# In-place operand combinations in the Winograd right-hand form builder, under the late-phase tile budgets

A Trainium2 kernel in Tile, reviewed for correctness before it was run.

## The reference

~~~python
import jax, jax.numpy as jnp
from jax import lax
import numpy as np
D_MODEL = 1024
BATCH = 1
SEQ = 1024
DEPTH = 1
CHUNK = 64
CONV_WIDTH = D_MODEL
CONV_GROUPS = 16
CONV_K = 3
LRU_WIDTH = D_MODEL
LRU_HEADS = 16
LRU_HEAD_DIM = LRU_WIDTH // LRU_HEADS
LRU_CONV_K = 4
LRU_C = 8.0
D_FF = ((-(-8 * D_MODEL // 3)) + 255) // 256 * 256
RMS_EPS = 1e-6
IN_WIDTHS = (CONV_WIDTH, CONV_WIDTH, CONV_WIDTH, LRU_WIDTH, LRU_WIDTH, D_MODEL, D_MODEL)
IN_TOTAL = sum(IN_WIDTHS)
SPLIT_POINTS = tuple(int(v) for v in np.cumsum(IN_WIDTHS)[:-1])
kernel_name = "hybrid_shortconv_rglru_gated_merge"
def rmsnorm(x, g):
    xf = x.astype(jnp.float32)
    var = jnp.mean(xf * xf, axis=-1, keepdims=True)
    return (xf * lax.rsqrt(var + RMS_EPS) * g.astype(jnp.float32)).astype(x.dtype)
def causal_depthwise_conv(x, w, b=None):
    K = w.shape[0]
    S = x.shape[1]
    xp = jnp.pad(x, ((0, 0), (K - 1, 0), (0, 0)))
    y = xp[:, 0:S] * w[0]
    for k in range(1, K):
        y = y + xp[:, k:k + S] * w[k]
    if b is not None:
        y = y + b
    return y
def rg_lru(x, w_a, b_a, w_x, b_x, lam):
    Bsz, S, W = x.shape
    f32 = jnp.float32
    xf = x.astype(f32)
    xh = xf.reshape(Bsz, S, LRU_HEADS, LRU_HEAD_DIM)
    r = jax.nn.sigmoid(jnp.einsum('bshd,hde->bshe', xh, w_a.astype(f32)).reshape(Bsz, S, W) + b_a.astype(f32))
    i = jax.nn.sigmoid(jnp.einsum('bshd,hde->bshe', xh, w_x.astype(f32)).reshape(Bsz, S, W) + b_x.astype(f32))
    log_a = -LRU_C * r * jax.nn.softplus(-lam.astype(f32))
    a = jnp.exp(log_a)
    b = jnp.sqrt(-jnp.expm1(2.0 * log_a)) * (i * xf)
    n_chunks = S // CHUNK
    a_c = a.reshape(Bsz, n_chunks, CHUNK, W)
    b_c = b.reshape(Bsz, n_chunks, CHUNK, W)
    def combine(left, right):
        a_l, b_l = left
        a_r, b_r = right
        return a_l * a_r, a_r * b_l + b_r
    a_cum, h_loc = lax.associative_scan(combine, (a_c, b_c), axis=2)
    def step(h_prev, inp):
        a_cum_k, h_loc_k = inp
        h = h_loc_k + a_cum_k * h_prev[:, None, :]
        return h[:, -1], h
    h0 = jnp.zeros((Bsz, W), f32)
    _, hs = lax.scan(step, h0, (jnp.moveaxis(a_cum, 1, 0), jnp.moveaxis(h_loc, 1, 0)))
    return jnp.moveaxis(hs, 0, 1).reshape(Bsz, S, W).astype(x.dtype)
def setup_inputs(seed: int = 0) -> dict:
    key = jax.random.key(seed)
    ks = jax.random.split(key, 24)
    f32 = jnp.float32
    nrm = lambda k, shape, fan_in: jax.random.normal(k, shape, f32) * (fan_in ** -0.5)
    x = jax.random.normal(ks[0], (BATCH, SEQ, D_MODEL), f32)
    ln1_g = 1.0 + 0.02 * jax.random.normal(ks[1], (DEPTH, D_MODEL), f32)
    w_in = nrm(ks[2], (DEPTH, D_MODEL, IN_TOTAL), D_MODEL)
    conv_a_w = nrm(ks[3], (DEPTH, CONV_K, CONV_WIDTH), CONV_K)
    conv_b_w = nrm(ks[4], (DEPTH, LRU_CONV_K, LRU_WIDTH), LRU_CONV_K)
    conv_b_b = 0.02 * jax.random.normal(ks[5], (DEPTH, LRU_WIDTH), f32)
    lru_wa = nrm(ks[6], (DEPTH, LRU_HEADS, LRU_HEAD_DIM, LRU_HEAD_DIM), LRU_HEAD_DIM)
    lru_ba = 0.02 * jax.random.normal(ks[7], (DEPTH, LRU_WIDTH), f32)
    lru_wx = nrm(ks[8], (DEPTH, LRU_HEADS, LRU_HEAD_DIM, LRU_HEAD_DIM), LRU_HEAD_DIM)
    lru_bx = 0.02 * jax.random.normal(ks[9], (DEPTH, LRU_WIDTH), f32)
    u = jax.random.uniform(ks[10], (DEPTH, LRU_WIDTH), f32, 0.9, 0.999)
    s = u ** (1.0 / LRU_C)
    lru_lambda = jnp.log(s) - jnp.log1p(-s)
    w_out_a = nrm(ks[11], (DEPTH, CONV_WIDTH, D_MODEL), CONV_WIDTH)
    w_out_b = nrm(ks[12], (DEPTH, LRU_WIDTH, D_MODEL), LRU_WIDTH)
    gate_bias = 0.02 * jax.random.normal(ks[13], (DEPTH, 2, D_MODEL), f32)
    w_o = nrm(ks[14], (DEPTH, D_MODEL, D_MODEL), D_MODEL)
    ln2_g = 1.0 + 0.02 * jax.random.normal(ks[15], (DEPTH, D_MODEL), f32)
    w_ffn_gate = nrm(ks[16], (DEPTH, D_MODEL, D_FF), D_MODEL)
    w_ffn_up = nrm(ks[17], (DEPTH, D_MODEL, D_FF), D_MODEL)
    w_ffn_down = nrm(ks[18], (DEPTH, D_FF, D_MODEL), D_FF)
    final_g = 1.0 + 0.02 * jax.random.normal(ks[19], (D_MODEL,), f32)
    return {"x": x, "ln1_g": ln1_g, "w_in": w_in, "conv_a_w": conv_a_w,
            "conv_b_w": conv_b_w, "conv_b_b": conv_b_b, "lru_wa": lru_wa,
            "lru_ba": lru_ba, "lru_wx": lru_wx, "lru_bx": lru_bx,
            "lru_lambda": lru_lambda, "w_out_a": w_out_a, "w_out_b": w_out_b,
            "gate_bias": gate_bias, "w_o": w_o, "ln2_g": ln2_g,
            "w_ffn_gate": w_ffn_gate, "w_ffn_up": w_ffn_up,
            "w_ffn_down": w_ffn_down, "final_g": final_g}
def reference(x, ln1_g, w_in, conv_a_w, conv_b_w, conv_b_b, lru_wa, lru_ba,
              lru_wx, lru_bx, lru_lambda, w_out_a, w_out_b, gate_bias, w_o,
              ln2_g, w_ffn_gate, w_ffn_up, w_ffn_down, final_g):
    for l in range(DEPTH):
        h = rmsnorm(x, ln1_g[l])
        proj = h @ w_in[l]
        b_a, c_a, x_a, x_b, g_b, gate_a_logit, gate_b_logit = jnp.split(proj, SPLIT_POINTS, axis=-1)
        y_a = b_a * causal_depthwise_conv(c_a * x_a, conv_a_w[l])
        u_b = causal_depthwise_conv(x_b, conv_b_w[l], conv_b_b[l])
        y_b = rg_lru(u_b, lru_wa[l], lru_ba[l], lru_wx[l], lru_bx[l], lru_lambda[l])
        y_b = y_b * jax.nn.gelu(g_b)
        merged = (jax.nn.sigmoid(gate_a_logit + gate_bias[l, 0]) * (y_a @ w_out_a[l])
                  + jax.nn.sigmoid(gate_b_logit + gate_bias[l, 1]) * (y_b @ w_out_b[l]))
        x = x + merged @ w_o[l]
        h = rmsnorm(x, ln2_g[l])
        x = x + (jax.nn.silu(h @ w_ffn_gate[l]) * (h @ w_ffn_up[l])) @ w_ffn_down[l]
    return rmsnorm(x, final_g)
_drawn_inputs = setup_inputs
def setup_inputs(seed=0):
    import zlib
    import numpy as np
    out = dict(_drawn_inputs(seed))
    spreads = {}
    factors = {'ln1_g': 2.743,
     'lru_ba': 59.662,
     'lru_bx': 54.703,
     'gate_bias': 8.0,
     'ln2_g': 12.072,
     'final_g': 8.047,
     'conv_b_b': 4.791}
    for name, (base, spread) in spreads.items():
        noise = np.random.default_rng([zlib.crc32(name.encode()), seed]).standard_normal(out[name].shape)
        drawn = base * np.exp(spread * noise) if base else spread * noise
        out[name] = __import__('jax').numpy.asarray(drawn.astype(out[name].dtype))
    for name, factor in factors.items():
        out[name] = (out[name] * factor).astype(out[name].dtype)
    return out
~~~

## The kernel before

This version deadlocked:

~~~text
DeadlockException: Deadlock detected!
Tile ld834_5165 (needed by I-5167, InstDMACopy from kernel.py::523) is waiting for a slot of tag 'v' of pool 'vp' (bufs=2); all of that tag's slots are held by ld814_5026, ld815_5027.
Tile t2758_4677 (needed by I-4678, InstTensorTensor from kernel.py::130) is waiting for a slot of tag 'sum' of pool 'sb' (bufs=3); all of that tag's slots are held by s751_4646, t2754_4667, t2756_4672.
Tile raw741_4600 (needed by I-4601, InstDMACopy from kernel.py::185) is waiting for a slot of tag 'raw' of pool 'sb' (bufs=6); all of that tag's slots are held by raw712_4443, raw713_4445, raw714_4447, raw738_4594, raw739_4596, raw740_4598.
If the tiles on a line above must be live at the same time, raise bufs= for their tag or give some of them another tag.
  line 793, in kernel: with tile.TileContext(nc) as tc:
~~~

~~~python
from collections import deque
from contextlib import ExitStack
import concourse.bass as bass
import concourse.tile as tile
from concourse import mybir
from concourse._compat import with_exitstack
F32 = mybir.dt.float32
F32R = mybir.dt.float32r
AF = mybir.ActivationFunctionType
ALU = mybir.AluOpType
P = 128
T = 1024
D = 1024
KT = D // P
HN = 512
H0, H1 = slice(0, HN), slice(HN, T)
NFF = 22
EPS = 1e-6
NF, NW, NRAW, NSUM, NS, NT = 28, 6, 6, 3, 5, 10
LEAD = 5
GROUPS = ((0, 3), (3, 3), (6, 4))
LAST = 20
PIECES = ((0, 512, (1, 4)), (512, 256, (1, 4, 6)), (768, 256, (1, 4, 6)))
FIN_AT, FIN_N = 2, 1
V_CA, V_CB, V_CBB, V_BA, V_BX, V_LAM = 0, 24, 56, 64, 72, 80
V_GA, V_GB, V_G1, V_G2, V_GF = 88, 96, 104, 112, 120
NV = 128
PRODS = {
    "P1": ("A11", "B11", "a", True),
    "P5": ("S1", "T1", "c", True),
    "P6": ("S2", "T2", "b", False),
    "P2": ("A12", "B21", "a", False),
    "P7": ("S3", "T3", "b", False),
    "P4": ("A22", "T4", "b", False),
    "P3": ("S4", "B22", "c", False),
}
FORMS = ("B11", "T1", "T2", "B21", "T3", "T4", "B22")
@with_exitstack
def trunk(ctx: ExitStack, tc: tile.TileContext, xT, w_first, w_std, w_in, w_ob, w_oa, w_o, w_gu, wd0, wd1, wd2, w_dl,
          lru, vec, out):
    nc = tc.nc
    cp = ctx.enter_context(tc.tile_pool(name="cp", bufs=1))
    sb = ctx.enter_context(tc.tile_pool(name="sb", bufs=1))
    dr = ctx.enter_context(tc.tile_pool(name="dr", bufs=1, space=bass.MemoryType.DRAM))
    pp = ctx.enter_context(tc.tile_pool(name="pp", bufs=2, space=bass.MemoryType.PSUM))
    cnt = [0]
    def nm(s):
        cnt[0] += 1
        return f"{s}{cnt[0]}"
    def form(s):
        return sb.tile([P, 2, HN], F32R, tag="f", name=nm(s), bufs=NF)
    def wide(s, dt=F32):
        return sb.tile([P, T], dt, tag="f", name=nm(s), bufs=NF)
    def wtile(s):
        return sb.tile([P, 2, HN], F32R, tag="w", name=nm(s), bufs=NW)
    def raw_t(s):
        return sb.tile([P, HN], F32, tag="raw", name=nm(s), bufs=NRAW)
    def sum_t(s, dt=F32):
        return sb.tile([P, HN], dt, tag="sum", name=nm(s), bufs=NSUM)
    pool = {"s": tc.tile_pool(name="lp", bufs=1)}
    pool["now"] = pool["s"].__enter__()
    def second_pool():
        tick(1000)
        pool["s"].__exit__(None, None, None)
        pool["now"] = ctx.enter_context(tc.tile_pool(name="vp", bufs=1))
        pool["late"] = True
    def half(s, dt=F32):
        if "late" in pool:
            return sum_t(s, dt)
        return pool["now"].tile([P, HN], dt, tag="s", name=nm(s), bufs=NS)
    def late_t(s):
        return pool["now"].tile([P, T], F32, tag="v", name=nm(s), bufs=2)
    def tt(s):
        return sb.tile([P, T], F32, tag="t", name=nm(s), bufs=NT)
    def bank(tag):
        return pp.tile([P, HN], F32, tag=tag, name=nm("ps" + tag), bufs=2)
    sc = cp.tile([P, NV], F32, name="sc")
    nc.gpsimd.dma_start(sc, vec)
    ones_r = cp.tile([P, P], F32R, name="ones_r")
    nc.vector.memset(ones_r.bitcast(F32), 1.0)
    epst = cp.tile([P, 1], F32, name="epst")
    nc.vector.memset(epst, EPS)
    def col(base, c):
        return sc[:, base + c : base + c + 1]
    def split(src, hi, lo):
        nc.scalar.activation(hi, src, AF.Copy)
        nc.vector.tensor_sub(lo, src, hi.bitcast(F32))
    def split_w(src, s, n=HN):
        w = wtile(s)
        split(src, w[:, 0, :n], w[:, 1, :n])
        return w
    def mm(o, l, r, start, stop):
        nc.tensor.matmul(o, lhsT=l, rhs=r, start=start, stop=stop, skip_group_check=True)
    def sum_split(S, banks, tile_of):
        for h, b in zip((H0, H1), banks):
            hi, lo = tile_of("shi"), tile_of("slo")
            split(S[:, h], hi, lo)
            for i, s in enumerate((lo, hi)):
                mm(b, ones_r, s, i == 0, i == 1)
    def rstd(pst, R, v, y):
        n = pst.shape[-1]
        if n > 256:
            nc.scalar.activation(y, pst, AF.Ln, scale=1.0 / D, bias=epst[:, 0:1])
            nc.scalar.activation(y, y, AF.Exp, scale=-0.5)
        else:
            nc.scalar.activation(y, pst, AF.Sqrt, scale=1.0 / D, bias=epst[:, 0:1])
        nc.vector.tensor_scalar(v, pst, 1.0 / D, EPS, op0=ALU.mult, op1=ALU.add)
        if n <= 256:
            nc.vector.reciprocal(y, y)
        nc.vector.tensor_mul(v, v, y)
        nc.vector.scalar_tensor_tensor(v, v, -0.5, y, op0=ALU.mult, op1=ALU.mult)
        nc.vector.scalar_tensor_tensor(R, v, 1.5, y, op0=ALU.add, op1=ALU.mult)
    def form_steps(y, F, qs):
        def keep(n, q, src):
            f = form(n.lower())
            split(src, f[:, 0, :], f[:, 1, :])
            F[n][q] = f
        def b11(q):
            a, b = y[2 * q], y[2 * q + 1]
            keep("B11", q, a[:, H0])
            nc.vector.tensor_sub(a[:, H0], a[:, H0], a[:, H1])
        ts = {}
        def b21(q):
            b = y[2 * q + 1]
            keep("B21", q, b[:, H0])
            nc.vector.tensor_sub(b[:, H0], b[:, H0], ts[q])
        def t2(q):
            a, b = y[2 * q], y[2 * q + 1]
            t = half("t2")
            nc.vector.tensor_add(t, b[:, H1], a[:, H0])
            keep("T2", q, t)
            ts[q] = t
        def t1(q):
            keep("T1", q, y[2 * q][:, H0])
        def t3(q):
            a, b = y[2 * q], y[2 * q + 1]
            nc.vector.tensor_sub(a[:, H1], a[:, H1], b[:, H1])
            keep("T3", q, a[:, H1])
        def t4(q):
            keep("T4", q, y[2 * q + 1][:, H0])
        def b22(q):
            keep("B22", q, y[2 * q + 1][:, H1])
        return [[lambda q=q, f=f: f(q) for q in qs] for f in (b11, t1, t2, b21, t3, t4, b22)]
    seq = []
    class Pair:
        def __init__(self, w, F, nk, ev, c11=None):
            self.w, self.F, self.nk, self.ev, self.c11 = w, F, nk, ev, c11
            self.wf = {}
            self.raw = None
            self.classic = False
            self.banks = {}
            self.before, self.after = {}, {}
    def add_stage(pairs, late=False):
        for i, p in enumerate(pairs):
            plist.append(p)
            full = [(p, x, 0, p.nk) for x in ("P1", "P5", "P6", "P2", "P7")]
            prev = add_stage.prev
            end = [] if prev is None else [(prev, x, 0, prev.nk) for x in ("P4", "P3")]
            if late and i < 2:
                p.classic = True
                part = [(p, x, 0, p.nk - 1) for x in ("P1", "P5", "P6")]
                if i == 0:
                    seq.extend(part[:2] + end[:1] + part[2:] + end[1:])
                else:
                    seq.extend(part)
                    for o in pairs[:2]:
                        seq.extend((o, x, o.nk - 1, o.nk) for x in ("P1", "P5", "P6"))
                    a, b = ([(o, x, 0, o.nk) for x in ("P2", "P7")] for o in pairs[:2])
                    seq.extend(a + b[:1] + end + b[1:])
            elif end:
                seq.extend(full[:2] + end[:1] + full[2:3] + end[1:] + full[3:])
            else:
                seq.extend(full)
            add_stage.prev = p
    add_stage.prev = None
    plist = []
    def end_stages():
        seq.extend((add_stage.prev, x, 0, add_stage.prev.nk) for x in ("P4", "P3"))
    def load_w(p):
        if p.raw is not None:
            return
        p.raw, p.sums = {}, {}
        for n, i in (("A11", 0), ("A22", 3), ("A21", 2), ("A12", 1)):
            p.raw[n] = raw_t("raw")
            nc.sync.dma_start(p.raw[n][:, : p.nk * P], p.w[:, i].rearrange("p k m -> p (k m)"))
    def left_form(p, x):
        n = PRODS[x][0]
        if n in p.wf:
            return
        c = p.nk * P
        load_w(p)
        if n == "A11" and p is not plist[-1]:
            load_w(plist[plist.index(p) + 1])
        r, s = p.raw, p.sums
        def add(t, a, b):
            nc.vector.tensor_add(t[:, :c], a[:, :c], b[:, :c])
            s[n] = t
        if n == "S1":
            add(sum_t("s"), r["A21"], r["A22"])
        if n == "S2":
            add(s["S1"], s["S1"], r["A11"])
        if n == "S4":
            add(s["S2"], s["S2"], r["A12"])
        if n == "S3":
            add(sum_t("s"), r["A11"], r["A21"])
        p.wf[n] = split_w((s[n] if n in s else r[n])[:, :c], "w" + n.lower(), c)
    bg = deque()
    def tick(n=1):
        for _ in range(n):
            if bg:
                bg.popleft()()
    def product(p, x, k0, k1):
        wn, bn, tag, opens = PRODS[x]
        if tag not in p.banks:
            p.banks[tag] = bank(tag)
        b, w = p.banks[tag], p.wf[wn]
        for k in range(k0, k1):
            f = p.F[bn][k]
            for n, (i, j) in enumerate(((1, 0), (0, 1), (0, 0))):
                mm(b, w[:, i, k * P : (k + 1) * P], f[:, j, :],
                   (opens or p.classic and x == "P6") and k == 0 and n == 0, k == p.nk - 1 and n == 2)
    def evacuate(p, x):
        b = p.banks
        if x == "P1":
            p.t = tt("ca"), tt("cb")
            if p.classic:
                nc.scalar.activation(p.t[1][:, H0], b["a"], AF.Copy)
            else:
                b["b"] = bank("b")
                nc.scalar.activation(b["b"], b["a"], AF.Copy, scale=-1.0)
        t0, t1 = p.t
        if x == "P5" and not p.classic:
            nc.scalar.activation(t1[:, H1], b["c"], AF.Copy)
        if x == "P6":
            if p.classic:
                nc.vector.tensor_sub(t0[:, H1], b["b"], t1[:, H0])
            else:
                nc.scalar.activation(t0[:, H1], b["b"], AF.Copy)
        if x == "P2":
            if p.c11:
                p.c11(0, t0[:, H0], b["a"])
            else:
                nc.scalar.activation(t0[:, H0], b["a"], AF.Copy)
        if x == "P7":
            if p.classic:
                nc.vector.tensor_sub(t1[:, H1], b["b"], t1[:, H0])
                nc.vector.tensor_sub(t1[:, H1], t1[:, H1], b["c"])
            else:
                nc.vector.tensor_sub(t1[:, H1], b["b"], t1[:, H1])
        if x == "P4":
            if p.classic:
                nc.vector.tensor_sub(t1[:, H0], b["b"], t1[:, H0])
            elif p.c11:
                p.c11(1, t1[:, H0], b["b"])
            else:
                nc.scalar.activation(t1[:, H0], b["b"], AF.Copy)
        if x == "P3":
            nc.vector.tensor_sub(t0[:, H1], b["c"], t0[:, H1])
            p.ev(t0, t1)
    def new_forms(nk=4):
        return {n: [None] * nk for n in FORMS}
    def at_last(pair, y, F, qs):
        early = 2 if len(qs) < len(F["B11"]) else 4
        for i, group in enumerate(form_steps(y, F, qs)):
            x = ("P5", "P5", "P2" if early == 2 else "P6", "P2", "P7", "P4", "P3")[i]
            if i < 2:
                group, rest = group[:early], group[early:]
                pair.after.setdefault("P2", []).extend(rest)
            pair.after.setdefault(x, []).extend(group)
    dsa = [dr.tile([P, T], F32, name=f"dsa{c}") for c in range(KT)]
    dsb = [dr.tile([P, T], F32, name=f"dsb{c}") for c in range(KT)]
    dya = [dr.tile([P, T], F32, name=f"dya{c}") for c in range(KT)]
    dyb = [dr.tile([P, T], F32, name=f"dyb{c}") for c in range(KT)]
    dmb = [dr.tile([P, T], F32, name=f"dmb{c}") for c in range(KT)]
    dx2 = [dr.tile([P, T], F32, name=f"dx2{c}") for c in range(KT)]
    dmi = [dr.tile([P, T], F32, name=f"dmi{c}") for c in range(NFF)]
    lam = sc[:, V_LAM : V_LAM + 8]
    sp = cp.tile([P, 8], F32, name="sp")
    e1 = cp.tile([P, 8], F32, name="e1")
    e2 = cp.tile([P, 8], F32, name="e2")
    e3 = cp.tile([P, 8], F32, name="e3")
    cpos = cp.tile([P, 8], F32, name="cpos")
    cneg = cp.tile([P, 8], F32, name="cneg")
    def softplus():
        nc.scalar.activation(e1, lam, AF.Abs)
        nc.scalar.activation(e1, e1, AF.Exp, scale=-1.0)
        nc.gpsimd.tensor_scalar(e2, e1, 2.0, None, op0=ALU.add)
        nc.vector.reciprocal(e2, e2)
        nc.gpsimd.tensor_mul(e1, e1, e2)
        nc.gpsimd.tensor_mul(e2, e1, e1)
        nc.gpsimd.tensor_scalar(e3, e2, 2.0 / 17, 2.0 / 15, op0=ALU.mult, op1=ALU.add)
        for d in (13, 11, 9, 7, 5, 3, 1):
            nc.gpsimd.tensor_mul(e3, e3, e2)
            nc.gpsimd.tensor_scalar(e3, e3, 2.0 / d, None, op0=ALU.add)
        nc.gpsimd.tensor_mul(e3, e3, e1)
        nc.gpsimd.tensor_scalar(sp, lam, -1.0, 0.0, op0=ALU.mult, op1=ALU.max)
        nc.gpsimd.tensor_add(sp, sp, e3)
        nc.gpsimd.tensor_scalar(cpos, sp, 8.0, None, op0=ALU.mult)
        nc.gpsimd.tensor_scalar(cneg, sp, -8.0, None, op0=ALU.mult)
    def conv_taps(u, src, base, nk, which=None):
        for k in which or range(nk - 1):
            sh = nk - 1 - k
            nc.vector.scalar_tensor_tensor(
                u[:, sh:], src[:, : T - sh], base(k), u[:, sh:], op0=ALU.mult, op1=ALU.add
            )
    hs = [None] * KT
    def lru_steps(c, xb):
        st = {}
        def conv():
            u = tt("u")
            st["u"] = u
            nc.scalar.activation(u, xb, AF.Identity, scale=col(V_CB + 24, c), bias=col(V_CBB, c))
            conv_taps(u, xb, lambda k: col(V_CB + 8 * k, c), 4, (0,))
        def conv2():
            conv_taps(st["u"], xb, lambda k: col(V_CB + 8 * k, c), 4, (1, 2))
        def weights():
            r = raw_t("lraw")
            nc.sync.dma_start(r[:, : 2 * P], lru[c].rearrange("p g m -> p (g m)"))
            w = pool["now"].tile([P, 2, 2 * P], F32R, tag="lw", name=nm("lw"), bufs=1)
            split(r[:, : 2 * P], w[:, 0], w[:, 1])
            st["w"] = w[:, 0], w[:, 1]
        def gates(h):
            u = st["u"]
            if h is H0:
                weights()
            hi, lo = half("uh", F32R), half("ul", F32R)
            split(u[:, h], hi, lo)
            whi, wlo = st["w"]
            bs = bank("x"), bank("x")
            for g, b in enumerate(bs):
                gs = slice(g * P, (g + 1) * P)
                for n, (l, r) in enumerate(((wlo, hi), (whi, lo), (whi, hi))):
                    mm(b, l[:, gs], r, n == 0, n == 2)
            r, i = half("r"), half("i")
            nc.scalar.activation(r, bs[0], AF.Sigmoid, bias=col(V_BA, c))
            nc.scalar.activation(i, bs[1], AF.Sigmoid, bias=col(V_BX, c))
            st["r"], st["i"] = r, i
        def decay(h):
            r = st["r"]
            a, w = half("aa"), half("w")
            nc.scalar.activation(a, r, AF.Exp, scale=cneg[:, c : c + 1])
            nc.scalar.activation(r, r, AF.Tanh, scale=cpos[:, c : c + 1])
            nc.scalar.activation(w, a, AF.Square)
            nc.gpsimd.tensor_mul(st["i"], st["i"], st["u"][:, h])
            nc.vector.scalar_tensor_tensor(w, w, 1.0, r, op0=ALU.add, op1=ALU.mult)
            nc.scalar.activation(w, w, AF.Sqrt)
            st["a"], st["b"] = a, w
        def scan(h):
            u, a, w = st["u"], st["a"], st["b"]
            nc.vector.tensor_mul(w, w, st["i"])
            init = 0.0 if h is H0 else u[:, HN - 1 : HN]
            nc.vector.tensor_tensor_scan(u[:, h], a, w, init, op0=ALU.mult, op1=ALU.add)
            if h is H1:
                hs[c] = u
        return [conv, conv2, lambda: gates(H0), lambda: decay(H0), lambda: scan(H0),
                lambda: gates(H1), lambda: decay(H1), lambda: scan(H1)]
    def ev_xb(q):
        def f(t0, t1):
            for c, t in ((2 * q, t0), (2 * q + 1, t1)):
                bg.extend(lru_steps(c, t))
        return f
    def ev_g(q):
        def f(t0, t1):
            for t in (t0, t1):
                nc.scalar.activation(t[:, H1], t[:, H1], AF.Gelu_apprx_tanh)
            def step(c, t):
                nc.vector.tensor_mul(t, t, hs[c])
                nc.gpsimd.dma_start(dyb[c], t)
            bg.extend(lambda c=c, t=t: step(c, t) for c, t in ((2 * q, t0), (2 * q + 1, t1)))
        return f
    def gate_done(c, t, base, dst):
        nc.scalar.activation(t, t, AF.Sigmoid, bias=col(base, c))
        nc.gpsimd.dma_start(dst[c], t)
    def ev_gate(q, base, dst):
        def f(t0, t1):
            for i, t in enumerate((t0, t1)):
                nc.scalar.activation(t[:, H1], t[:, H1], AF.Sigmoid, bias=col(base, 2 * q + i))
                nc.gpsimd.dma_start(dst[2 * q + i], t)
        return f
    def c11_act(func, base=None, q=0):
        def f(i, dst, src):
            if base is None:
                nc.scalar.activation(dst, src, func)
            else:
                nc.scalar.activation(dst, src, func, bias=col(base, 2 * q + i))
        return f
    cx = {}
    def ev_c(q):
        def f(t0, t1):
            cx[q] = t0, t1
        return f
    def ev_x(q):
        def f(t0, t1):
            def step(i, t):
                c, s = 2 * q + i, cx[q][i]
                nc.vector.tensor_mul(s, s, t)
                nc.scalar.activation(t, s, AF.Copy, scale=col(V_CA + 16, c))
            def step2(i, t):
                conv_taps(t, cx[q][i], lambda k: col(V_CA + 8 * k, 2 * q + i), 3)
                if i == 1:
                    cx[q] = t0, t1
            for i, t in enumerate((t0, t1)):
                bg.append(lambda i=i, t=t: step(i, t))
                bg.append(lambda i=i, t=t: step2(i, t))
        return f
    def ev_b(q):
        def f(t0, t1):
            def step(i, t):
                nc.vector.tensor_mul(t, t, cx[q][i])
                nc.gpsimd.dma_start(dya[2 * q + i], t)
            bg.extend(lambda i=i, t=t: step(i, t) for i, t in enumerate((t0, t1)))
        return f
    xs, wfs, h1 = [], [], []
    std = [[bank(t), bank(t)] for t in "abc"]
    sums = [bank("x"), bank("x")]
    for _ in range(10):
        nc.tensor.matmul(sums[0][:, :P], lhsT=ones_r, rhs=ones_r, start=True, stop=True)
    raws = []
    def load_first(k):
        x = tt("x")
        src = xT[k * P : (k + 1) * P, :]
        r = raw_t("raw")
        if k == 0:
            nc.sync.dma_start(x[:, H0], src[:, H0])
            nc.scalar.dma_start(r[:, : 3 * P], w_first[k])
            nc.sync.dma_start(x[:, H1], src[:, H1])
        else:
            nc.sync.dma_start(r[:, : 3 * P], w_first[k])
            nc.sync.dma_start(x, src)
        xs.append(x)
        raws.append(r)
    def std_mm(k, w, cols, banks):
        hi, lo = h1[k]
        for h, b in zip((H0, H1), banks):
            for n, (l, r) in enumerate(((1, hi), (0, lo), (0, hi))):
                r2 = r if n != 1 else lo
                mm(b, w[:, l, cols], (hi, lo, hi)[n][:, h], k == 0 and n == 0, k == KT - 1 and n == 2)
    LAG = 2
    S = wide("S")
    def first_mm(k):
        for n in range(3):
            std_mm(k, wfs[k], slice(n * P, (n + 1) * P), std[n])
    load_first(0)
    load_first(1)
    R = wide("R")
    for k in range(KT):
        if k + 2 < KT:
            load_first(k + 2)
        x = xs[k]
        wfs.append(split_w(raws[k][:, : 3 * P], "wf", 3 * P))
        hi, lo = wide("h", F32R), wide("h", F32R)
        for hh in ((H0, H1) if k == 0 else (slice(0, T),)):
            nc.scalar.activation(hi[:, hh], x[:, hh], AF.Copy, scale=col(V_G1, k))
            nc.vector.scalar_tensor_tensor(
                lo[:, hh], x[:, hh], col(V_G1, k), hi[:, hh].bitcast(F32), op0=ALU.mult, op1=ALU.subtract
            )
        h1.append((hi, lo))
        if k == 0:
            nc.scalar.activation(S, x, AF.Square)
        else:
            sq = wide("sq")
            nc.scalar.activation(sq, x, AF.Square)
            nc.vector.tensor_add(S, S, sq)
        if k == KT - 1:
            sum_split(S, sums, lambda s: wide(s, F32R)[:, :HN])
            for h, b in zip((H0, H1), sums):
                rstd(b, R[:, h], wide("v")[:, :HN], wide("y")[:, :HN])
        if k >= LAG:
            first_mm(k - LAG)
    for k in range(KT - LAG, KT):
        first_mm(k)
    F1 = new_forms()
    for k in range(KT):
        nc.vector.scalar_tensor_tensor(xs[k], xs[k], col(V_G1, k), R, op0=ALU.mult, op1=ALU.mult)
    steps = form_steps(xs, F1, range(4))
    def std_out(c, banks):
        g = wide("sg")
        for h, b in zip((H0, H1), banks):
            nc.vector.tensor_mul(g[:, h], b, R[:, h])
        gate_done(c, g, V_GA, dsa)
    last = [bank("x"), bank("x")]
    for i in range(2):
        r = raw_t("raw")
        nc.sync.dma_start(r, w_std[:, 4 * i : 4 * i + 4].rearrange("p k m -> p (k m)"))
        w = split_w(r, "ws")
        for k in range(4 * i, 4 * i + 4):
            std_mm(k, w, slice((k % 4) * P, (k % 4 + 1) * P), last)
    for c in range(3):
        std_out(c, std[c])
    std_out(3, last)
    softplus()
    pairs = []
    n_in = [0]
    def proj(ev, c11=None):
        pairs.append(Pair(w_in[n_in[0]], F1, 4, ev, c11))
        n_in[0] += 1
    for q in range(4):
        proj(ev_xb(q))
        proj(ev_c(q))
        proj(ev_x(q))
        proj(ev_b(q))
        proj(ev_g(q), c11_act(AF.Gelu_apprx_tanh))
    for q in range(2, 4):
        proj(ev_gate(q, V_GA, dsa), c11_act(AF.Sigmoid, V_GA, q))
    for q in range(4):
        proj(ev_gate(q, V_GB, dsb), c11_act(AF.Sigmoid, V_GB, q))
    add_stage(pairs)
    first_pair = pairs[0]
    def loads_before(pair, x, src, n0, n1, into):
        def f():
            for c in range(n0, n1):
                t = tt("y")
                nc.gpsimd.dma_start(t, src[c])
                into[c - n0] = t
        pair.before.setdefault(x, []).append(f)
    F2, y2 = new_forms(), [None] * KT
    pairs[-3].before.setdefault("P1", []).append(second_pool)
    loads_before(pairs[-2], "P7", dyb, 0, KT, y2)
    pairs[-1].before.setdefault("P1", []).append(lambda: at_last(pairs[-1], y2, F2, range(4)))
    def loaded(src, c0):
        ts = late_t("ld"), late_t("ld")
        for i, t in enumerate(ts):
            nc.gpsimd.dma_start(t, src[c0 + i])
        return ts
    def ev_ob(q):
        def f(t0, t1):
            for i, (t, s) in enumerate(zip((t0, t1), loaded(dsb, 2 * q))):
                nc.vector.tensor_mul(t, t, s)
                nc.gpsimd.dma_start(dmb[2 * q + i], t)
        return f
    pb = [Pair(w_ob[q], F2, 4, ev_ob(q)) for q in range(4)]
    add_stage(pb)
    F3, y3 = new_forms(), [None] * KT
    loads_before(pb[-2], "P7", dya, 0, KT, y3)
    pb[-1].before.setdefault("P1", []).append(lambda: at_last(pb[-1], y3, F3, range(4)))
    mg = [None] * KT
    F4 = new_forms()
    def ev_oa(q):
        def f(t0, t1):
            s = loaded(dsa, 2 * q)
            for i, t in enumerate((t0, t1)):
                nc.vector.tensor_mul(t, t, s[i])
            s = loaded(dmb, 2 * q)
            for i, t in enumerate((t0, t1)):
                nc.vector.tensor_add(t, t, s[i])
                mg[2 * q + i] = t
            if q == 3:
                for group in form_steps(mg, F4, (3,)):
                    for g in group:
                        g()
        return f
    pa_ = [Pair(w_oa[q], F3, 4, ev_oa(q)) for q in range(4)]
    add_stage(pa_)
    pa_[-1].before.setdefault("P1", []).append(lambda: at_last(pa_[-1], mg, F4, range(3)))
    F5, h2, S2 = new_forms(), [None] * KT, {}
    def ev_o(q):
        def f(t0, t1):
            xs_ = loaded([xT[m * P : (m + 1) * P, :] for m in range(KT)], 2 * q)
            for i, (t, x) in enumerate(zip((t0, t1), xs_)):
                m = 2 * q + i
                nc.vector.tensor_add(x, x, t)
                nc.scalar.activation(t, x, AF.Copy, scale=col(V_G2, m))
                h2[m] = t
                nc.gpsimd.dma_start(dx2[m], x)
                if m == 0:
                    S2[0] = pool["now"].tile([P, T], F32, name="S2")
                for h in (H0, H1):
                    if m == 0:
                        nc.scalar.activation(S2[0][:, h], x[:, h], AF.Square)
                    else:
                        sq = sum_t("sq")
                        nc.scalar.activation(sq, x[:, h], AF.Square)
                        nc.vector.tensor_add(S2[0][:, h], S2[0][:, h], sq)
            if q == 3:
                for group in form_steps(h2, F5, (3,)):
                    for g in group:
                        g()
        return f
    po = [Pair(w_o[q], F4, 4, ev_o(q)) for q in range(4)]
    add_stage(po, late=True)
    po[-1].before.setdefault("P1", []).append(lambda: at_last(po[-1], h2, F5, range(3)))
    gs = {}
    def norm2():
        banks = [bank("x"), bank("x")]
        sum_split(S2[0], banks, lambda s: sum_t(s, F32R))
        for h, b in zip((H0, H1), banks):
            rstd(b, S2[0][:, h], sum_t("v"), sum_t("y"))
    def mul_r(eng, t):
        for h in (H0, H1):
            eng.tensor_mul(t[:, h], t[:, h], S2[0][:, h])
    def ev_fg(i):
        def f(t0, t1):
            for t in (t0, t1):
                mul_r(nc.vector, t)
                nc.scalar.activation(t, t, AF.Silu)
                mul_r(nc.vector, t)
            gs[0] = t0, t1
        return f
    def ev_fu(i):
        def f(t0, t1):
            for n, t in enumerate((t0, t1)):
                nc.vector.tensor_mul(t, t, gs[0][n])
                nc.gpsimd.dma_start(dmi[2 * i + n], t)
        return f
    pf = []
    for i in range(NFF // 2):
        pf.append(Pair(w_gu[2 * i], F5, 4, ev_fg(i)))
        pf.append(Pair(w_gu[2 * i + 1], F5, 4, ev_fu(i)))
    add_stage(pf, late=True)
    pf[1].after.setdefault("P6", []).append(norm2)
    x2 = [None] * KT
    prev = pf
    pds = []
    for gi, ((q0, n), w) in enumerate(zip(GROUPS, (wd0, wd1, wd2))):
        F, y = new_forms(n), [None] * (2 * n)
        def ev_d(q, gi=gi):
            def f(t0, t1):
                for i, (t, s) in enumerate(zip((t0, t1), loaded(dx2, 2 * q))):
                    m = 2 * q + i
                    nc.vector.tensor_add(t, t, s)
                    if gi < len(GROUPS) - 1:
                        nc.gpsimd.dma_start(dx2[m], t)
                    else:
                        x2[m] = t
            return f
        loads_before(prev[-2], "P7", dmi, 2 * q0, 2 * (q0 + n), y)
        prev[-1].before.setdefault("P1", []).append(
            lambda p=prev[-1], y=y, F=F, n=n: at_last(p, y, F, range(n)))
        pds.append([Pair(w[q], F, n, ev_d(q)) for q in range(4)])
        add_stage(pds[-1])
        prev = pds[-1]
    end_stages()
    for group in steps[:2]:
        for g in group:
            g()
    order = [(p, x) for p, x, k0, k1 in seq]
    wi = [0]
    def feed(upto):
        while wi[0] < min(upto, len(order)):
            left_form(*order[wi[0]])
            wi[0] += 1
    feed(2)
    for group in steps[2:]:
        for g in group:
            g()
    feed(LEAD + 1)
    for i, (p, x, k0, k1) in enumerate(seq):
        if k0 == 0:
            for f in p.before.pop(x, ()):
                f()
        product(p, x, k0, k1)
        if k1 == p.nk:
            evacuate(p, x)
        feed(i + 2 + LEAD)
        if k1 == p.nk:
            for f in p.after.pop(x, ()):
                f()
        tick(1)
    NL = NFF - LAST
    mids = []
    for j in range(LAST, NFF):
        t = tt("ml")
        nc.gpsimd.dma_start(t, dmi[j])
        hi, lo = wide("mh", F32R), wide("ml", F32R)
        split(t, hi, lo)
        mids.append((hi, lo))
    wl = []
    for g in range(KT // 2):
        r = raw_t("raw")
        nc.sync.dma_start(r, w_dl[g])
        wl.append(split_w(r, "wl"))
    def finish(o, n, pool, xs, ss):
        q = bank("x")[:, :n]
        for i, (hi, lo) in enumerate(ss):
            for j, s in enumerate((lo, hi)):
                mm(q, ones_r, s, i == 0 and j == 0, i == len(ss) - 1 and j == 1)
        Rp, v, y = (wide("r")[:, :n] for _ in range(3))
        rstd(q, Rp, v, y)
        tiles = {}
        def step(m):
            g = T // n
            if m % g == 0:
                tiles[0] = wide("o")
            i = m % g
            dst = tiles[0][:, i * n : (i + 1) * n]
            if m in pool:
                nc.gpsimd.tensor_mul(dst, xs[m], Rp)
            else:
                nc.vector.scalar_tensor_tensor(dst, xs[m], col(V_GF, m), Rp, op0=ALU.mult, op1=ALU.mult)
            if m % 2:
                dma = nc.sync if m % 4 == 1 else nc.scalar
                dma.dma_start(
                    out[(m - 1) * P : (m + 1) * P, o : o + n].rearrange("(i p) t -> p i t", p=P),
                    tiles[0][:, (i - 1) * n : (i + 1) * n].rearrange("p (i t) -> p i t", i=2),
                )
        return [lambda m=m: step(m) for m in range(KT)]
    pend, fsteps = None, []
    for o, n, pool in PIECES:
        S3 = wide("S3")[:, :n]
        xp, ss = [], []
        def sp2(s):
            hi, lo = wide("qh", F32R)[:, :n], wide("ql", F32R)[:, :n]
            split(s, hi, lo)
            ss.append((hi, lo))
        for m in range(KT):
            p = bank("abc"[m % 3])[:, :n]
            w = wl[m // 2]
            for i in range(NL):
                c0 = ((m % 2) * NL + i) * P
                hi, lo = mids[i]
                for z, (l, r) in enumerate(((1, hi), (0, lo), (0, hi))):
                    mm(p, w[:, l, c0 : c0 + P], r[:, o : o + n], i == 0 and z == 0, i == NL - 1 and z == 2)
            x = x2[m][:, o : o + n]
            nc.vector.tensor_add(x, x, p)
            xp.append(x)
            if m == 0:
                nc.scalar.activation(S3, x, AF.Square)
            else:
                q = wide("sq")[:, :n]
                nc.scalar.activation(q, x, AF.Square)
                nc.gpsimd.tensor_add(S3, S3, q)
                if m == KT - 1:
                    sp2(S3)
            if m in pool:
                nc.scalar.activation(x, x, AF.Copy, scale=col(V_GF, m))
            if m == FIN_AT and pend is not None:
                fsteps = finish(*pend)
            if m == KT - 1 or o + n < T:
                for _ in range(FIN_N if m < KT - 1 else len(fsteps)):
                    if fsteps:
                        fsteps.pop(0)()
        pend = (o, n, pool, xp, ss)
    for f in finish(*pend):
        f()
def kernel(x, ln1_g, w_in, conv_a_w, conv_b_w, conv_b_b, lru_wa, lru_ba, lru_wx, lru_bx, lru_lambda,
           w_out_a, w_out_b, gate_bias, w_o, ln2_g, w_ffn_gate, w_ffn_up, w_ffn_down, final_g):
    import numpy as np
    import concourse.bacc as bacc
    from concourse.bass_utils import run_bass_kernel_spmd
    def cols(a):
        a = np.asarray(a)
        return a.reshape(-1, KT, P).transpose(2, 0, 1).reshape(P, -1)
    def chunks(w):
        w = np.asarray(w)
        k, n = w.shape
        return w.reshape(k // P, P, n // P, P).transpose(2, 1, 0, 3)
    def paired(w, tiles, k0=0, nk=None):
        w = w[np.asarray(tiles)]
        nk = w.shape[2] // 2 if nk is None else nk
        w = w[:, :, 2 * k0 : 2 * (k0 + nk)]
        w = w.reshape(-1, 2, P, nk, 2, P).transpose(0, 2, 1, 4, 3, 5)
        return np.ascontiguousarray(w).reshape(-1, P, 4, nk, P)
    vec = np.concatenate(
        [cols(a) for a in (conv_a_w[0], conv_b_w[0], conv_b_b[0], lru_ba[0], lru_bx[0], lru_lambda[0],
                           gate_bias[0], ln1_g[0], ln2_g[0], final_g)], axis=1)
    wi = chunks(w_in[0])
    C_B, C_C, C_X, C_XB, C_G, C_GA, C_GB = range(0, 56, 8)
    first = np.ascontiguousarray(wi[C_GA : C_GA + 3].transpose(2, 1, 0, 3)).reshape(KT, P, 3 * P)
    tiles = []
    for q in range(4):
        for c in (C_XB, C_C, C_X, C_B, C_G):
            tiles += [c + 2 * q, c + 2 * q + 1]
    tiles += list(range(C_GA + 4, C_GA + 8)) + list(range(C_GB, C_GB + 8))
    wg, wu, wd = chunks(w_ffn_gate[0]), chunks(w_ffn_up[0]), chunks(w_ffn_down[0])
    pg, pu = paired(wg, range(NFF)), paired(wu, range(NFF))
    wdl = wd[:, :, LAST:].reshape(KT // 2, 2, P, NFF - LAST, P).transpose(0, 2, 1, 3, 4)
    wa, wx = np.asarray(lru_wa)[0], np.asarray(lru_wx)[0]
    lru = np.zeros((KT, P, 2, P), wa.dtype)
    for c in range(KT):
        for g, w in enumerate((wa, wx)):
            lru[c, :64, g, :64] = w[2 * c]
            lru[c, 64:, g, 64:] = w[2 * c + 1]
    arrays = {
        "xT": np.ascontiguousarray(np.asarray(x)[0].T),
        "w_first": first,
        "w_std": np.ascontiguousarray(wi[C_GA + 3]),
        "w_in": paired(wi, tiles),
        "w_ob": paired(chunks(w_out_b[0]), range(KT)),
        "w_oa": paired(chunks(w_out_a[0]), range(KT)),
        "w_o": paired(chunks(w_o[0]), range(KT)),
        "w_gu": np.ascontiguousarray(np.stack([pg, pu], axis=1)).reshape(NFF, P, 4, 4, P),
        "wd0": paired(wd, range(KT), *GROUPS[0]),
        "wd1": paired(wd, range(KT), *GROUPS[1]),
        "wd2": paired(wd, range(KT), *GROUPS[2]),
        "w_dl": np.ascontiguousarray(wdl).reshape(KT // 2, P, -1),
        "lru": lru,
        "vec": np.ascontiguousarray(vec),
    }
    nc = bacc.Bacc("TRN2", target_bir_lowering=False, num_devices=1)
    args = [nc.dram_tensor(f"in_{n}", a.shape, mybir.dt.from_np(a.dtype), kind="ExternalInput").ap()
            for n, a in arrays.items()]
    o = nc.dram_tensor("out_0", (D, T), F32, kind="ExternalOutput").ap()
    with tile.TileContext(nc) as tc:
        trunk(tc, *args, o)
    r = run_bass_kernel_spmd(nc, [{f"in_{n}": a for n, a in arrays.items()}], core_ids=[0])
    return np.ascontiguousarray(r.results[0]["out_0"].T)[None]
~~~

## The change

Each pair of activation tiles is turned into the seven right-hand forms of a Winograd 2x2 product. The T2 combination used to sit in a scratch tile that stayed alive until the B21 step, and in the late phase that tile came from the three-slot `sum` tag. The new code writes T2 over the first half of the even tile, whose earlier content T1 has already been split into its form. The B21 step then subtracts that half from the odd tile's first half, so building the forms needs no scratch slot.

~~~diff
--- before.py
+++ after.py
@@ -118,19 +118,16 @@
         def b11(q):
             a, b = y[2 * q], y[2 * q + 1]
             keep("B11", q, a[:, H0])
             nc.vector.tensor_sub(a[:, H0], a[:, H0], a[:, H1])
-        ts = {}
         def b21(q):
-            b = y[2 * q + 1]
+            a, b = y[2 * q], y[2 * q + 1]
             keep("B21", q, b[:, H0])
-            nc.vector.tensor_sub(b[:, H0], b[:, H0], ts[q])
+            nc.vector.tensor_sub(b[:, H0], b[:, H0], a[:, H0])
         def t2(q):
             a, b = y[2 * q], y[2 * q + 1]
-            t = half("t2")
-            nc.vector.tensor_add(t, b[:, H1], a[:, H0])
-            keep("T2", q, t)
-            ts[q] = t
+            nc.vector.tensor_add(a[:, H0], b[:, H1], a[:, H0])
+            keep("T2", q, a[:, H0])
         def t1(q):
             keep("T1", q, y[2 * q][:, H0])
         def t3(q):
             a, b = y[2 * q], y[2 * q + 1]
~~~

## The check

The check is the build for the chip, then a run in the instruction-level simulator with its race detector on. The run must end, and the outputs must be finite and agree with the reference within bounds. The ways it can end:

A. it passes
B. a data race: two accesses to the same memory (SBUF, PSUM or DRAM) that nothing orders, a PSUM bank conflict among them
C. a semaphore race: a wait that different increments can meet, or an increment or clear that is not ordered with a wait and can change what the wait sees
D. deadlock or hang: instructions wait on each other for ever, whether the build finds the cycle, the simulator stops, or the run times out
E. NaN or inf turns up in an output or on the way
F. wrong values: finite, but they differ from the reference by more than the check allows
G. a read of memory that was never written or still holds another tile's data, or an access out of bounds
H. the build refuses the kernel: no space, an operand or instruction that the hardware rules do not allow, or a check of the builder such as low-precision accumulation
I. the chip stops the program with an error

## The review, before the run

**Algebra of the edit.** After `b11`, `a[:, H0]` holds B11-B12, and `t1` copies it into a form. `t2` overwrites it with B22+B11-B12, and `b21` computes B21-T2 from it. `t3`, `t4` and `b22` read only `a[:, H1]` and `b`. Same values as before; safe.

**Order in `at_last`.** With `early == 4`, `t1` follows P5, `t2` follows P6 and `b21` follows P2. With `early == 2`, the P2 list runs `b11(2)`, `t1(2)`, all `t2`, then all `b21`. T1 is always split before it is overwritten. The even tile already lived until `t3`, so no lifetime grows.

**The reported deadlock.** Four T2 tiles plus one S1 tile competed for three `sum` slots. That demand is gone. The `v` and `raw` lines in the report follow from it.

**`sum` (3).** Ordinary pairs hold two. The late stages reach three at S3 of the first pair. `ev_o` holds two plus `sq`, and `norm2` holds one plus two. Fits.

**`f` (28).** Each new group of forms replaces a group whose last product is done. Fits.

**`t` (10).** Eight loaded tiles plus one pair make ten. The next pair's first write waits for the earlier pair's P3 and store, which need nothing from it. Fits.

**`v` and PSUM.** `loaded` takes two `v` slots at a time. Tags a, b and c never exceed two banks, including in the classic pairs. Fits.

**SBUF.** `lp` and `vp` are 12 KiB each and share space. The total is about 207.3 KiB, against the roughly 208 KiB usable according to the Trainium skill's SBUF page. Tight, but it fits.

**`raw` (6), ordinary pairs.** S3 of pair p comes before the next pair's A11 form, so A11 and A21 are free by then. A22 and A12 of p plus four of p+1 make six. Fits.

**`raw` in `add_stage(po, late=True)`.** This place deserves the least trust. For the first two pairs p0 and p1, `left_form` follows `seq` in this order: A11(p0), S1(p0), A22(prev), S2(p0), S4(prev), A11(p1), S1(p1), S2(p1), A12(p0), S3(p0), A12(p1), A22(p0), S4(p0), and so on.

`load_w` fills A11, A22, A21, A12 for p0 and then for p1. S1(p1) adds A21 and A22 of p1. At that point p0 still holds all four raws:
- A11 and A21 wait for S3(p0). Its `sum_t("s")` tile is first written after the S1(p1) tile of the same tag.
- A12 waits for the A12(p0) split. Its `w` tile comes after those of S1(p1) and S2(p1).
- A22 waits for the A22(p0) split, which is later still in `w`.

First writes within a tag follow code order, so none of these can overtake S1(p1). The old report agrees: raw713, A22 of `pb[0]`, was still held although `w` was not listed as full, because its split queued behind the blocked S3.

So p0's four raws plus A11 and A22 of p1 fill all six slots, and A21(p1) needs a seventh. Its DMA waits for a p0 release, every p0 release waits behind S1(p1), and S1(p1) waits for that DMA. This cycle does not involve T2, so the edit does not touch it. The old build stopped before reaching it. The first two `pf` pairs repeat the pattern.

**`w` (6) in the same stage.** S1(p1) also needs a seventh `w` slot in code order, but P4 and P3 of the previous pair free slots independently. That wait resolves.

**Numerics.** P1 to P7 recombine to C11, C12, C21 and C22, in the classic branch too. The classic P7 reads bank c before P3 adds to it.

The build should refuse to schedule, naming tag `raw` with bufs=6.

A 0.05, B 0.01, C 0.01, D 0.88, E 0.01, F 0.02, G 0.01, H 0.01, I 0.00

Forecast: D.

## The result

The version deadlocked.

~~~text
DeadlockException: Deadlock detected!
Tile raw960_5922 (needed by I-5923, InstDMACopy from kernel.py::182) is waiting for a slot of tag 'raw' of pool 'sb' (bufs=6); all of that tag's slots are held by raw936_5775, raw937_5777, raw938_5779, raw939_5781, raw958_5918, raw959_5920.
Tile ld1060_6512 (needed by I-6514, InstDMACopy from kernel.py::520) is waiting for a slot of tag 'v' of pool 'vp' (bufs=2); all of that tag's slots are held by ld1039_6378, ld1040_6379.
If the tiles on a line above must be live at the same time, raise bufs= for their tag or give some of them another tag.
  line 790, in kernel: with tile.TileContext(nc) as tc:
~~~

## The repair

A later version passed the same check. Against the failing version:

~~~diff
--- before.py
+++ after.py
@@ -144,7 +144,7 @@
             self.w, self.F, self.nk, self.ev, self.c11 = w, F, nk, ev, c11
             self.wf = {}
             self.raw = None
-            self.classic = False
+            self.classic = self.lone = False
             self.banks = {}
             self.before, self.after = {}, {}
     def add_stage(pairs, late=False):
@@ -154,7 +154,7 @@
             prev = add_stage.prev
             end = [] if prev is None else [(prev, x, 0, prev.nk) for x in ("P4", "P3")]
             if late and i < 2:
-                p.classic = True
+                p.classic, p.lone = True, i == 0
                 part = [(p, x, 0, p.nk - 1) for x in ("P1", "P5", "P6")]
                 if i == 0:
                     seq.extend(part[:2] + end[:1] + part[2:] + end[1:])
@@ -177,7 +177,9 @@
         if p.raw is not None:
             return
         p.raw, p.sums = {}, {}
-        for n, i in (("A11", 0), ("A22", 3), ("A21", 2), ("A12", 1)):
+        order = ("A11", "A21", "A22", "A12") if p.lone else ("A11", "A22", "A21", "A12")
+        for n in order:
+            i = ("A11", "A12", "A21", "A22").index(n)
             p.raw[n] = raw_t("raw")
             nc.sync.dma_start(p.raw[n][:, : p.nk * P], p.w[:, i].rearrange("p k m -> p (k m)"))
     def left_form(p, x):
@@ -189,7 +191,7 @@
         if n == "A11" and p is not plist[-1]:
             load_w(plist[plist.index(p) + 1])
         r, s = p.raw, p.sums
-        def add(t, a, b):
+        def add(t, a, b, n=n):
             nc.vector.tensor_add(t[:, :c], a[:, :c], b[:, :c])
             s[n] = t
         if n == "S1":
@@ -198,8 +200,8 @@
             add(s["S1"], s["S1"], r["A11"])
         if n == "S4":
             add(s["S2"], s["S2"], r["A12"])
-        if n == "S3":
-            add(sum_t("s"), r["A11"], r["A21"])
+        if n == ("S2" if p.lone else "S3"):
+            add(sum_t("s"), r["A11"], r["A21"], "S3")
         p.wf[n] = split_w((s[n] if n in s else r[n])[:, :c], "w" + n.lower(), c)
     bg = deque()
     def tick(n=1):
~~~

## Which parts matter

Each of these was run through the same check:

- only the part of the repair at lines 147 to 147 (from `self.classic = False`) of the failing version: deadlocked, as before
- only the part of the repair at lines 157 to 157 (from `p.classic = True`) of the failing version: deadlocked, as before
- only the part of the repair at lines 192 to 192 (from `def add(t, a, b):`) of the failing version: deadlocked, as before
- the repair without its part at lines 157 to 157 (from `p.classic = True`) of the failing version: deadlocked, as before
- the repair without its part at lines 180 to 180 (from `for n, i in (("A11", 0), ("A22", 3), ("A21", 2), ("A12", 1)):`) of the failing version: passed the check
- the repair without its part at lines 201 to 202 (from `if n == "S3":`) of the failing version: deadlocked, as before

## Why

**Fault.** The late branch of `add_stage` puts P1, P5 and P6 of the second pair before P2 and P7 of the first. `load_w` and `left_form` were sized for ordinary pairs, whose S3 comes before the next pair's A11 form. The edit changed only `form_steps`. The `sum` line is gone from the message, but this ring remained.

**Which pair.** Every `nm` call takes one number. `load_w` for a pair runs at the A11 form of the pair before it.

Suppose raw936–939 belong to `po[0]`, loaded at A11 of `pa_[3]`. Before the next load come:
- nine left-form names (seven `w`, two sums), 940–948 if taken together;
- four loads in `ev_oa(1)`;
- five names from `pa_[3]`: banks a, b and c, and the tiles ca and cb.

That is 18 names, so the next load starts at raw958. Hence raw958–961 are A11, A22, A21 and A12 of `po[1]`, and raw960 is its A21.

The count continues to the second line. Numbers 962–1038 hold 77 names: 18 `w`, 5 sums, 8 raws, 28 forms, 8 loads, 6 banks and 4 result tiles. So ld1039 and ld1040 belong to `ev_o(0)`. Nineteen more names lead to ld1060, in `ev_o(1)`.

**Code order of the ring:**
1. raw936–939 are loaded.
2. raw958–961 are loaded.
3. S1 of `po[1]` reads raw960 and raw959, and S2 of `po[1]` follows.
4. The A12 split of `po[0]` comes, then its S3.
5. The A22 split of `po[0]` comes.

raw936–939, raw958 and raw959 fill the six slots, so raw960 waits. S1 of `po[1]` waits for raw960. Every holder is freed only behind that S1:
- raw936 and raw938 wait for S3 of `po[0]`, whose `sum` tile is first written after the S1 tile of `po[1]`.
- raw939 and raw937 wait for splits whose `w` tiles come after those of S1 and S2 of `po[1]`.
- raw958 and raw959 are read by S2 and S1 of `po[1]` themselves.

**The `v` line is a consequence.** ld1060 comes after its holders in code. The holders wait for `nc.vector.tensor_add(x, x, t)`, which needs the result tiles of `po[0]`. Their last writes need P3 and P4 of `po[0]`, whose S4 and A22 forms are also behind the ring.

**What cures it.** `if n == ("S2" if p.lone else "S3")` makes S3 of the first late pair at its S2 step. All readers of its A11 and A21 then precede S1 of `po[1]`, and two slots come free. A22 and A12 of `po[0]` plus four tiles of `po[1]` make six. At S2 the `sum` tag holds three tiles: that of `pa_[3]`, and S1 and S3 of `po[0]`. The first is released at S4 of `pa_[3]`, which also precedes S1 of `po[1]`. This is a cure: lifetimes change and no buffer count does.

The runs agree. Without lines 201–202 it deadlocks. Without line 157 it deadlocks, because `lone` is never true. Lines 147, 157 and 192 each alone change nothing.

Lines 147 and 192 are carriers: they define the attribute and accept the key "S3". Removing either was not run; by the code, a missing attribute or a fourth argument would raise an error. The load order at line 180 is not needed for the cure, since the repair without it passed.

**Not settled.** The failing build does not report `pf[0]` and `pf[1]`, which have the same order. Whether they would have stalled on their own is not run. What line 180 is for is not shown.

## On a chip

No program reaches a chip: the exception is raised at build, on the line `with tile.TileContext(nc) as tc:`. The checker is not being over-strict, since with six slots and this order no release can come first. This rests on the code and the tool message; nothing was run on a chip.

## The review in hindsight

The forecast and the cause were both right. The deciding step was to list the left forms of the late stage in `seq` order instead of trusting the count for ordinary pairs. That showed S1 of `po[1]` needing a seventh raw tile while all four of `po[0]` were held. The second half was just as necessary: for each raw tile of `po[0]` the review asked which first write within a tag stood before its release. That closed the escape that the scheduler might run S3 or the splits early.

The message matched slot for slot: four tiles of `po[0]`, A11 and A22 of `po[1]`, and A21 waiting. The `v` paragraph called that tag safe and the message lists it, but only behind the `raw` ring; the repair leaves its two buffers alone.

The review did not mention that S4 of `po[0]` also reads A12. This does no harm, because that addition works in place and needs no new slot, so the A12 split is what binds. The remark that the `pf` pairs repeat the pattern is still untested.

## What to carry to other kernels

When one slot shortage is removed, count the other tags again over every order in which the same helper runs, above all where a special branch interleaves two users. For each slot held, find the last reader in code order and ask whether it comes before the instruction that needs the next slot; first writes within a tag cannot overtake one another. A shortage of this kind can be cured by moving the last read earlier, without raising `bufs`. When a deadlock report has several lines, find which one closes a ring by itself: here the `v` line only followed from the `raw` line.
